# A change to a kernel

A Trainium2 kernel in raw Bass. Each change is traced through the code before it is run; then its result is given, and at the end why.

## The inputs

From the reference program:

~~~python
D_MODEL = 1024
BATCH = 1
SEQ = 256
DEPTH = 1
DEC_BATCH = 8
DEC_SEQ = 1
PAST_LEN = 256
PAGE_SIZE = 128
HEAD_DIM = 64
NSA_HEADS = 8
NSA_KV_HEADS = 2
NSA_GROUP = NSA_HEADS // NSA_KV_HEADS
CMP_BLOCK = 32
CMP_STRIDE = 16
CMP_HIDDEN = 256
SEL_BLOCK = 64
N_SEL = 8
WINDOW = 512
NSA_Q_BLOCK = 64
MOBA_HEADS = 8
MOBA_BLOCK = 256
MOBA_TOPK = 3
MOBA_Q_BLOCK = 32
N_EXPERTS = 32
TOP_K = 4
D_FF = D_MODEL
SWIGLU_LIMIT = 7.0
SWIGLU_ALPHA = 1.702
MOE_BLOCK = 128
ROPE_THETA = 10000.0
EPS = 1e-6
NEG = -1e30
POS_BIG = 1e30
kernel_name = 'nsa_moba_gated_hybrid_moe_step'
~~~

The reference program's inputs, by name, type and shape:

~~~text
x_prompt: float32 [1, 256, 1024]
x_sample: float32 [8, 1, 1024]
cache_nsa_cmp_k: float32 [20, 128, 2, 64]
cache_nsa_cmp_v: float32 [20, 128, 2, 64]
cache_nsa_sel_k: float32 [20, 128, 2, 64]
cache_nsa_sel_v: float32 [20, 128, 2, 64]
cache_nsa_win_k: float32 [8, 256, 2, 64]
cache_nsa_win_v: float32 [8, 256, 2, 64]
cache_moba_k: float32 [20, 128, 8, 64]
cache_moba_v: float32 [20, 128, 8, 64]
page_table: int32 [8, 2]
norm_attn: float32 [1024]
w_in: float32 [1024, 4888]
g_qa: float32 [64]
g_ka: float32 [3, 64]
g_kc: float32 [64]
cmp_pos_k: float32 [32, 64]
cmp_w1_k: float32 [2048, 256]
cmp_w2_k: float32 [256, 64]
cmp_pos_v: float32 [32, 64]
cmp_w1_v: float32 [2048, 256]
cmp_w2_v: float32 [256, 64]
g_qb: float32 [64]
g_kb: float32 [64]
w_up_a: float32 [512, 1024]
w_up_b: float32 [512, 1024]
w_out: float32 [1024, 1024]
norm_ffn: float32 [1024]
w_router: float32 [1024, 32]
b_router: float32 [32]
w_gu: float32 [32, 1024, 2048]
b_gu: float32 [32, 2048]
w_down: float32 [32, 1024, 1024]
b_down: float32 [32, 1024]
~~~

## The kernel

This version passes the check below. Parts that the changes do not touch are left out, as marked.

~~~python
from contextlib import ExitStack
import numpy as np
import concourse.bass as bass
from concourse import mybir
F32 = mybir.dt.float32
I32 = mybir.dt.int32
BF16 = mybir.dt.bfloat16
U32 = mybir.dt.uint32
ALU = mybir.AluOpType
ACT = mybir.ActivationFunctionType
X = mybir.AxisListType.X
P = 128
D = 1024
KC = D // P
SEQ = 256
DB = 8
TOK = SEQ + DB
# ... lines 18 to 26 left out
NC = 15
CST_R = 16
HID = 256
NEXP, TOPK = 32, 4
CAP = 64
ROUNDS = -(-TOK // CAP)
# ... lines 33 to 43 left out
def constants():
    p = np.arange(P)
    parts = {}
    parts["ident"] = np.eye(P)
    pos = np.zeros((P, NT))
    pos[:, 0], pos[:, 1], pos[:, 2] = p, p + P, SEQ
    half = HD // 2
# ... lines 51 to 60 left out
    b, h, br = r // 8, r % 8, p // 64
    parts["dec_cmp"] = np.where((np.arange(120) // NC)[None, :] == b[:, None], 0.0, BIG)
    hc = np.arange(24)
    parts["gate_sel"] = (hc // 3 == h[:, None]) & (hc % 3 == 1 + br[:, None])
    parts["gate_cmp"] = (hc // 3 == h[:, None]) & (hc % 3 == 0)
    parts["own_nsa"] = np.arange(8)[None, :] == b[:, None]
    q = p % 32
    parts["own_moba"] = (np.arange(8)[None, :] == (q // 2)[:, None]) & (q < 16)[:, None]
# ... lines 69 to 91 left out
    at, cols = {}, 0
    for name, a in parts.items():
        n = int(np.prod(a.shape[1:]))
        at[name] = (cols, a.shape[1:])
        cols += n
    packed = np.concatenate([np.asarray(a, np.float32).reshape(P, -1) for a in parts.values()], 1)
    return at, np.ascontiguousarray(packed, dtype=np.float32)
def build(nc, t, const_at, const_w):
    ctx = ExitStack()
    with ctx:
        total = 53200
        arena = ctx.enter_context(nc.sbuf_tensor("arena", [P, total], F32))
        banks = ctx.enter_context(nc.psum_tensor("banks", [P, 8, 512], F32))
        def sem(name):
            return ctx.enter_context(nc.semaphore(name))
        dve_chain, chained = sem("dve_chain"), [0]
# ... lines 108 to 112 left out
        def at(offset, *dims):
            n = int(np.prod(dims))
            assert offset + n <= total, (offset, n)
            v = arena[:, offset:offset + n]
            if len(dims) == 1:
                return v
            names = "abcd"[:len(dims)]
            return v.rearrange(f"p ({' '.join(names)}) -> p {' '.join(names)}",
                               **{k: d for k, d in zip(names[1:], dims[1:])})
# ... lines 122 to 132 left out
        xnT = take(KC, TOK)
# ... lines 134 to 137 left out
        qaT, qbT, kbT = take(4, TOK), take(4, TOK), take(4, TOK)
        ksT, kwT = take(TOK), take(TOK)
# ... lines 140 to 142 left out
        out_at = region(2 * 4 * TOK)
        k_at = region(19 * P * 2)
        d_at = region(2 * 9 * 256 + 2 * 540)
        assert taken[0] <= total, taken[0]
        def const(name):
            c, shape = const_at[name]
            v = cst[:, c:c + int(np.prod(shape))]
            if len(shape) == 2:
                v = v.rearrange("p (a b) -> p a b", b=shape[1])
            return v
        ident, cos, sin = const("ident"), const("cos"), const("sin")
        causal, ones = const("causal"), const("ones")
# ... lines 155 to 173 left out
        ring_in = [sem(f"ring_in{s}") for s in range(RING)]
# ... lines 175 to 206 left out
        const_in, vec_in = sem("const_in"), sem("vec_in")
        pages_in = sem("pages_in")
        stored, store_count = {}, {}
        def store(eng, dst, src, group):
            if group not in stored:
                stored[group], store_count[group] = sem(f"stored_{group}"), 0
# ... lines 213 to 217 left out
        square_out = at(d_at + 4608, D)
        eps, sumsq, rstd = small[:, 8:9], small[:, 0:3], small[:, 4:7]
        x_in, gain_in, n_root, n_scaled, n_turned = [sem(f"n_x{i}") for i in range(NT)], sem("n_gain"), sem("n_root"), sem("n_scaled"), sem("n_turned")
        n_sq, n_kept, n_clear, n_gains = sem("n_sq"), [sem(f"n_kept{i}") for i in range(NT)], sem("n_clear"), sem("n_gains")
        proj_done, tile_out, dec_out, ss_done = sem("proj_done"), sem("p_tile_out"), sem("p_dec_out"), sem("p_ss")
        root_done, rope_done, v_copied = sem("p_root"), sem("p_rope"), sem("p_vcopied")
        p_turned, p_copied = sem("p_turned"), sem("p_copied")
        cache_in = sem("cache_in")
# ... lines 226 to 233 left out
        K_CMP, K_WIN, Q_A, Q_B, K_B, V_B = range(6)
# ... lines 235 to 240 left out
        turned_to = {Q_A: qaT, Q_B: qbT, K_B: kbT}
        stores = {K_CMP: [("k_c", 0, 0), ("v_c", 128, 1), ("k_s", 256, 2), ("v_s", 384, 3)], K_WIN: [("k_w", 0, 0), ("v_w", 128, 1)]}
        for n in (K_CMP, K_WIN, K_B, V_B):
            stored[n], store_count[n] = sem(f"stored_{n}"), 0
        cmp_rows = [at(d_at + 2304 * i, 9, NSA_G, 2 * HD) for i in range(2)]
        c_turned, c_out = sem("c_turned"), [sem("c_copied_act"), sem("c_copied_dve")]
        hid_done, h_chain, bent, h_ready = sem("hid_done"), sem("h_chain"), sem("bent"), sem("h_ready")
        packed_done, rows_out, c_ms, c_root, c_normed = sem("packed_done"), sem("rows_out"), sem("c_ms"), sem("c_root"), sem("c_normed")
        c_final, c_kept, c_zero, small_in, prompt_in = sem("c_final"), sem("c_kept"), sem("c_zero"), sem("small_in"), sem("prompt_in")
        rT = [at(k_at + 2432 * i, 19, P) for i in range(2)]
        vcZ, vc_rows = at(k_at + 4096, 4, P), at(k_at + 4608, 2, P)
        pre, cube, bend = ([at(d_at + 1080 * a + 270 * i, 270) for i in range(4)] for a in range(3))
        hidden = [at(d_at + 3240 + 540 * i, 2, NSA_G, 9 * NC) for i in range(2)]
        kc_rows = at(d_at + 4320, 2, P)
# ... lines 255 to 260 stand in the diff
        q_nsa, q_cmp, q_moba = at(blk_at, 576), at(blk_at + 576, 64), at(blk_at + 640, 4, 272)
        p_nsa, p_moba, p_cmp = at(blk_at + 1728, 257), at(blk_at + 1988, 257), at(blk_at + 2248, 120)
        pT_nsa, pT_new, pT_moba = at(blk_at + 2368, 2, 152), at(blk_at + 2672, 152), at(blk_at + 2824, 2, 88)
        pT_mnew, pT_cmp = at(blk_at + 3000, 88), at(blk_at + 3088, 88)
        own_new = at(blk_at + 3176, 2, 8)
        soft = at(blk_at + 3192, 24)
# ... lines 267 to 269 left out
        q_spread, k_turned, k_out, qk_done = sem("q_spread"), sem("k_turned"), [sem("k_out_act"), sem("k_out_dve")], sem("qk_done")
        gate_e, gate_done, gate_rows, d_min, d_exp = (sem("d_" + x) for x in ("ge", "gd", "gr", "min", "exp"))
        d_prob, d_turned, d_kept, pv_done, o_out, o_turned, o_kept = (sem("d_" + x) for x in ("prob", "turned", "kept", "pv", "oout", "oturned", "okept"))
        units = [("moba", j, 0) for j in range(4)] + [("nsa", j, i) for j in range(4) for i in range(2)]
        UNITS = len(units)
        def blocks_of(unit):
            kind, j, i = unit
            if kind == "moba":
                return [(0, kbT[:, j, :], P, 0), (1, kbT[:, j, :], 2 * P, P)]
            n = P * (i + 1)
            return [(i, ksT, n, 0), (i, kwT, n, n)]
# ... lines 281 to 286 left out
        sig = at(d_at, 16, TOK)
        cmp_s, cmp_p, cmp_pT = at(d_at + 4224, 2, 2, 60), at(d_at + 4544, 2, 2, P), at(d_at + 5056, 4, P)
        cmp_min, cmp_sum = at(d_at + 4464, 4, 4), at(d_at + 4480, 4, 4)
        mins = [at(d_at + 4496 + 4 * a, 4) for a in range(2)]
        sums = [at(d_at + 4504 + 4 * a, 4) for a in range(2)]
        s_done, a_min, a_exp, a_scaled, a_turned = (sem("a_" + x) for x in ("s", "min", "exp", "scaled", "turned"))
        a_kept, a_pv, a_out, cmp_sem, cmp_exp = [sem("a_kept_act"), sem("a_kept_dve")], sem("a_pv"), sem("a_out"), sem("cmp_sem"), sem("cmp_exp")
        cmp_read, cmp_ready, cmp_T, cmp_kept = sem("cmp_read"), sem("cmp_ready"), sem("cmp_T"), sem("cmp_kept")
        g_done, g_sig, up_done, up_scaled, merged, out_done, out_added, h_in = (sem("m_" + x) for x in ("g", "sig", "up", "scaled", "merged", "out", "added", "h"))
# ... lines 296 to 309 left out
        bias_in, bias_split, bias_left = sem("bias_in"), sem("bias_split"), sem("bias_left")
        bias = at(m_at, 3 * D)
        bias_parts = at(m_at + 3 * D, 3 * D // 2).bitcast(BF16)
        SPLIT = 3 * NEXP
        T0, T_CMP, T_HID, T_W2 = 0, 2, 4, 6
        S_NSA, S_MOBA, S_CMP = 4, 5, 6
# ... lines 316 to 327 left out
        def dense_loads(sp):
# ... lines 329 to 337 left out
            for name, src in (("s_k_w", "cache_nsa_win_k"), ("s_v_w", "cache_nsa_win_v")):
                store(sp, t[name][:, 0:SEQ].rearrange("b s h d -> b (s h d)"), t[src].rearrange("b s h d -> b (s h d)"), "windows")
# ... lines 340 to 358 left out
            sp.dma_start(h[0:DB, 2, :], t["x_sample"].rearrange("a b d -> (a b) d")).then_inc(h_in, 16)
# ... lines 360 to 365 left out
        def compress_pool(pool):
            pool.wait_ge(rope_done, 5)
            for i in range(2):
                nc.gpsimd.memset(rT[i][:, 18, :], 0.0).then_inc(c_zero, 1)
            pool.wait_ge(p_turned, 11)
            pool.wait_ge(v_copied, 3)
            for n in (K_CMP, K_WIN, K_B):
# ... lines 373 to 378 stand in the diff
            nc.gpsimd.memset(cmp_p, 0.0).then_inc(cmp_exp, 1)
            pool.wait_ge(pv_done, 2)
            nc.gpsimd.memset(xn2[:, 2, :], 0.0).then_inc(r_clear, 1)
            nc.gpsimd.memset(logits, 0.0).then_inc(r_clear, 1)
            nc.gpsimd.memset(top8, 0.0).then_inc(r_clear, 1)
            nc.gpsimd.memset(chosen, 0.0).then_inc(r_clear, 1)
# ... lines 385 to 410 left out
        def compress_pe(pe):
# ... lines 412 to 414 left out
            for job in range(20):
                if job >= 4:
                    pe.wait_ge(c_out[job % 2], job // 2 - 1)
                if job < 2:
                    mm = nc.tensor.transpose(banks[:, job % 4, 0:CST_R], pos_rows[job][0:CST_R, :], ident[0:CST_R, 0:CST_R])
                else:
# ... lines 421 to 423 left out
                    for g in range(NSA_G):
                        mm = nc.tensor.transpose(banks[:, job % 4, P * g:P * g + P], cmp_rows[i][:, q, g], ident)
# ... lines 426 to 439 left out
        def turn_keys(pe, b):
# ... lines 441 to 444 left out
            for k in range(3):
                job = 3 * b + k
                if job >= 4:
                    pe.wait_ge(k_out[job % 2], job // 2 - 1)
                for i in range(4):
                    c = [P * i, 512 + 512 * (i % 2) + P * (i // 2), 512 + 512 * (i % 2) + P * (2 + i // 2)][k]
                    mm = nc.tensor.transpose(banks[:, job % 4, P * i:P * i + P], rows[:, c:c + P], ident)
                mm.then_inc(k_turned, 1)
        def cached_scores(pe, b):
# ... lines 454 to 469 stand in the diff
                n = rows // NC
                for g in range(NSA_G):
                    for m in range(2):
                        mm = nc.tensor.matmul(banks[0:rows, 6 + i, P * part + HD * g:P * part + HD * g + HD],
                                              hidden[i][:, m, g, NC * s0:NC * (s0 + n)], w2[i][:, m, :], start=(m == 0), stop=(m == 1))
            mm.then_inc(packed_done, 1)
        def gate_tile(pe, f):
# ... lines 477 to 480 left out
            w = slot(GATES + f // 4, KC)
            for c in range(KC):
                mm = nc.tensor.matmul(banks[:, B_GATE, 0:TOK], w[:, c, P * (f % 4):P * (f % 4) + P], xnT[:, c, :], start=(c == 0), stop=(c == KC - 1))
            mm.then_inc(g_done, 1)
        def attend_pe(pe):
            turn_keys(pe, 0)
# ... lines 487 to 493 stand in the diff
            for j in range(4):
# ... lines 495 to 500 stand in the diff
            pe.wait_ge(c_normed, 1)
            for part, rows, _ in pieces:
                mm = nc.tensor.transpose(banks[:, 7, NC * part:NC * part + rows], kc_rows[0:rows, part, :], ident[0:rows, 0:rows])
            mm.then_inc(c_final, 1)
            for b in range(3, DB):
                cached_scores(pe, b)
                if b + 2 < DB:
                    turn_keys(pe, b + 2)
            pe.wait_ge(c_kept, 2)
            nc.tensor.matmul(banks[0:64, S_CMP, 0:120], q_cmp, kcT[:, NC:NC + 120], start=True, stop=True)
            pe.wait_ge(gate_done, 1)
            nc.tensor.matmul(banks[:, S_CMP, 128:152], const("req_rows")[0:DB, :], sig_nsa[0:DB, 2, :], start=True, stop=True).then_inc(gate_rows, 1)
# ... lines 513 to 521 left out
            def unit_scores(u):
# ... lines 523 to 526 left out
                q = (qbT if units[u][0] == "moba" else qaT)[:, units[u][1], :]
                for i, keys, n, c in blocks_of(units[u]):
                    for x in range(2):
                        half = slice(64 * x, 64 * x + 64)
                        mm = nc.tensor.matmul(banks[:, 2 * (u % 2) + x, c:c + n], q[half, P * i:P * i + P], keys[half, 0:n], start=True, stop=True)
                mm.then_inc(s_done, 1)
            def turn_probs(u):
# ... lines 534 to 536 left out
                for x in range(2):
# ... lines 538 to 540 left out
                    for i, _, n, c in blocks_of(units[u]):
                        for k in range(n // P):
                            mm = nc.tensor.transpose(banks[:, B_T + x, P * tile:P * tile + P], prob[u % 2][x][:, c + P * k:c + P * k + P], ident)
                            tile += 1
                    mm.then_inc(a_turned, 1)
            def unit_values(u):
# ... lines 547 to 555 left out
                if kind == "moba":
                    for i, _, n, _ in blocks_of(units[u]):
                        for k in range(n // P):
                            for x in range(2):
                                mm = nc.tensor.matmul(bank[x][:, P * i:P * i + P], v_moba[:, k, P * j + 64 * x:P * j + 64 * x + 64],
                                                      probT[u % 2][x][:, P * tile:P * tile + P], start=(k == 0), stop=(k == n // P - 1),
                                                      tile_position=(0, 64 * x))
                            tile += 1
                else:
                    for v in (v_sel, v_win):
                        for k in range(i + 1):
                            for x in range(2):
                                nc.tensor.matmul(bank[x][:, P * i:P * i + P], v[:, k, 64 * x:64 * x + 64], probT[u % 2][x][:, P * tile:P * tile + P],
                                                 start=(tile == 0), stop=False, tile_position=(0, 64 * x))
                            tile += 1
                    for x in range(2):
                        mm = nc.tensor.matmul(bank[x][:, P * i:P * i + P], vcZ[:, j, 64 * x:64 * x + 64], cmp_pT[:, 2 * x + i, :],
                                              start=False, stop=True, tile_position=(0, 64 * x))
                mm.then_inc(a_pv, 1)
            def turn_cached_probs():
                pe.wait_ge(a_min, 4 * UNITS)
                for i, (src, new) in enumerate(((p_nsa, own_new[:, 0, :]), (p_moba, own_new[:, 1, :]))):
                    pe.wait_ge(d_prob, i + 1)
                    for k in range(2):
                        nc.tensor.transpose(banks[:, i, P * k:P * k + P], src[:, P * k:P * k + P], ident)
                    nc.tensor.transpose(banks[0:8, i, 256:384], new, ident).then_inc(d_turned, 1)
                pe.wait_ge(d_prob, 3)
                nc.tensor.transpose(banks[0:120, 2, 0:64], p_cmp[0:64, :], ident[0:64, 0:64]).then_inc(d_turned, 1)
# ... lines 584 to 587 left out
            for n in range(4):
                mm = nc.tensor.transpose(banks[:, B_PV, P * n:P * n + P], cmp_p[:, n // 2, n % 2, :], ident)
# ... lines 590 to 602 left out
            for half in range(2):
# ... lines 604 to 607 left out
                rows = [cached_rows(VALUES + b // 2, b % 2) for b in range(DB)]
                for term in range(3):
                    for b in batches:
                        row, w = 32 * (b % 4), 8 * b
                        lhsT, rhs = ((pT_mnew[0:DB, w:w + 32], v_moba[0:DB, 2, :]) if term == 0 else
                                     (pT_moba[:, term - 1, w:w + 32], rows[b][:, 512 * term:512 * term + 512]))
                        nc.tensor.matmul(banks[row:row + 32, 4 + half, :], lhsT, rhs, start=(term == 0), stop=(term == 2), tile_position=(0, row))
                if half == 0:
                    pe.wait_ge(a_out, 8)
                for term in range(7):
                    for b in batches:
                        row, w = 32 * (b % 4), 8 * b
                        br, k = divmod(term, 3)
                        if term == 6:
                            lhsT, rhs = pT_cmp[0:120, w:w + 32], vc_rows[0:120, 1, :]
                        elif k == 0:
                            lhsT, rhs = pT_new[0:DB, 64 * br + w:64 * br + w + 32], (v_sel, v_win)[br][0:DB, 2, :]
                        else:
                            lhsT, rhs = pT_nsa[:, k - 1, 64 * br + w:64 * br + w + 32], rows[b][:, 256 * br + P * (k - 1):256 * br + P * k]
                        mm = nc.tensor.matmul(banks[row:row + 32, B_PV, P * half:P * half + P], lhsT, rhs, start=(term == 0), stop=(term == 6), tile_position=(0, row))
# ... lines 628 to 630 left out
            for n in range(2):
                nc.tensor.transpose(banks[:, 0, P * n:P * n + P], o_nsa[:, n, :], ident)
            for n in range(2):
                for j in range(4):
                    mm = nc.tensor.transpose(banks[:, 1 + n, P * j:P * j + P], o_moba[:, n, P * j:P * j + P], ident)
            mm.then_inc(o_turned, 1)
            gate_tile(pe, 15)
        def merge_pe(pe):
            pe.wait_ge(o_kept, 3)
            pe.wait_ge(g_sig, 16)
            for m in range(KC):
                for x, (o, n) in enumerate(((oaT, UP_A), (obT, UP_B))):
# ... lines 643 to 647 left out
                    for j in range(4):
                        mm = nc.tensor.matmul(banks[:, 4 + 2 * (m % 2) + x, 0:TOK], w[:, j, P * m:P * m + P], o[:, j, :], start=(j == 0), stop=(j == 3))
# ... lines 650 to 664 left out
        def attend_act(act):
# ... lines 666 to 673 left out
            for i, (dst, src, rows) in enumerate(((p_nsa, banks[:, S_NSA, 0:257], P), (p_moba, banks[:, S_MOBA, 0:257], P), (p_cmp[0:64, :], p_cmp[0:64, :], 64))):
                act.wait_ge(d_min, i + 1)
                nc.scalar.activation(dst, src, ACT.Exp, scale=-1.0, bias=soft[0:rows, i:i + 1], accum_out=soft[0:rows, 4 + i:5 + i]).then_inc(d_exp, 1)
# ... lines 677 to 679 left out
            def gate(f):
                act.wait_ge(g_done, f + 1)
                nc.scalar.activation(sig[:, f, :], banks[:, B_GATE, 0:TOK], ACT.Tanh, scale=0.5).then_inc(g_sig, 1)
# ... lines 683 to 712 left out
            for j in range(4):
                for x in range(2):
                    half = slice(64 * x, 64 * x + 64)
                    src = banks[half, 1:3, P * j + 2 * j + x:P * j + 2 * j + x + 97:32]
                    last = nc.scalar.copy(obT[half, j, SEQ:TOK].rearrange("p (n b) -> p n b", n=2), src)
            last.then_inc(o_kept, 1)
# ... lines 719 to 732 stand in the diff
            settle(nc.vector.tensor_scalar(flat, flat, 1.0, None, ALU.add))
            nc.vector.reciprocal(flat, flat).then_inc(gate_done, 1)
            for k in range(4):
                dve.wait_ge(hid_done, k + 1)
                bank = banks[:, 4 + k, :]
                settle(nc.vector.tensor_scalar(pre[k], bank[:, 0:270], bank[:, 270:271], None, ALU.add))
# ... lines 739 to 741 left out
        def attend_dve(dve):
# ... lines 743 to 752 left out
                for part, rows, _ in pieces:
                    nc.vector.tensor_scalar(dst[0:rows, part, :], banks[0:rows, 6 + i, P * part:P * part + P], 0.5, None, ALU.mult).then_inc(rows_out, 1)
            dve.wait_ge(rows_out, 4)
            x = kc_rows.rearrange("p a (g d) -> p (a g) d", d=HD)
            sq = kc_sq.rearrange("p (a d) -> p a d", d=HD)
# ... lines 758 to 763 stand in the diff
            settle(nc.vector.tensor_tensor(x, x, kc_ss.unsqueeze(2).broadcast_to([P, 4, HD]), ALU.mult))
            nc.vector.tensor_tensor(x, x, head_gain[:, 6, :].unsqueeze(1).broadcast_to([P, 4, HD]), ALU.mult).then_inc(c_normed, 1)
            dve.wait_ge(c_final, 1)
            nc.vector.tensor_copy(vcZ.rearrange("p a b -> p (a b)"), banks[:, 6, :]).then_inc(c_kept, 1)
            copy_keys(dve, nc.vector.tensor_copy, range(9, 24, 2))
            dve.wait_ge(qk_done, DB)
            for i in range(2):
                nc.vector.tensor_reduce(soft[:, i:i + 1], banks[:, S_NSA + i, 0:257], X, ALU.min).then_inc(d_min, 1)
            dve.wait_ge(gate_rows, 1)
            nc.vector.tensor_tensor_reduce(p_cmp[0:64, :], banks[0:64, S_CMP, 0:120], const("dec_cmp")[0:64, :], 1.0, 3e38,
                                           ALU.add, ALU.min, soft[0:64, 2:3]).then_inc(d_min, 1)
            nc.vector.tensor_tensor_reduce(o_nsa[:, 0, 0:24], banks[:, S_CMP, 128:152], const("gate_sel"), 1.0, 0.0, ALU.mult, ALU.add, soft[:, 8:9])
            settle(nc.vector.tensor_tensor_reduce(o_nsa[0:64, 1, 0:24], banks[0:64, S_CMP, 128:152], const("gate_cmp")[0:64, :], 1.0, 0.0, ALU.mult, ALU.add, soft[0:64, 10:11]))
            def compressed():
                dve.wait_ge(cmp_sem, 1)
                for g in range(2):
                    for i in range(2):
                        nc.vector.tensor_tensor(cmp_s[:, g, i, :].rearrange("p (j c) -> p j c", c=NC), banks[:, 2 + g, 60 * i:60 * i + 60].rearrange("p (j c) -> p j c", c=NC),
                                                const("cmp_out")[:, i, :].unsqueeze(1).broadcast_to([P, 4, NC]), ALU.add).then_inc(cmp_read, 1)
# ... lines 783 to 786 left out
            def compressed_rest():
                s = cmp_s.rearrange("p a b (j c) -> p (a b) j c", c=NC)
                dve.wait_ge(cmp_exp, 3)
                for i in range(2):
                    v = cmp_s[:, :, i, :].rearrange("p g (j c) -> p g j c", c=NC)
                    last = nc.vector.tensor_tensor(v, v, const("cmp_in")[:, i, :].unsqueeze(1).unsqueeze(1).broadcast_to([P, 2, 4, NC]), ALU.mult)
                settle(last)
# ... lines 794 to 798 left out
                for g in range(2):
                    last = nc.vector.tensor_tensor(cmp_sum[:, 2 * g:2 * g + 2, :], cmp_sum[:, 2 * g:2 * g + 2, :], gates[:, 0:2, g, :, 0], ALU.mult)
                settle(last)
                for g in range(2):
                    for i in range(2):
                        last = nc.vector.tensor_tensor(cmp_p[:, g, i, :].rearrange("p (j c) -> p j c", c=32)[:, :, 0:NC], cmp_s[:, g, i, :].rearrange("p (j c) -> p j c", c=NC),
                                                       cmp_sum[:, 2 * g + i, :].unsqueeze(2).broadcast_to([P, 4, NC]), ALU.mult)
                last.then_inc(cmp_ready, 1)
# ... lines 807 to 826 left out
            def unit_out(u):
                kind, j, i = units[u]
                if closes(units[u]):
                    dve.wait_ge(a_pv, u + 1)
                    nc.vector.tensor_copy((obT if kind == "moba" else oaT)[:, j, 0:SEQ], banks[:, B_PV, 0:SEQ]).then_inc(a_out, 1)
# ... lines 832 to 835 left out
            for i, (p, rows, cols) in enumerate(((p_nsa, P, 257), (p_moba, P, 257), (p_cmp, 64, 120))):
                dve.wait_ge(d_exp, i + 1)
                weight = soft[0:rows, 4 + i:5 + i]
                settle(nc.vector.reciprocal(weight, weight))
                if i != 1:
                    settle(nc.vector.tensor_tensor(weight, weight, soft[0:rows, 8 + i:9 + i], ALU.mult))
                scaled = nc.vector.tensor_scalar(p[0:rows, :], p[0:rows, :], weight, None, ALU.mult)
                if i < 2:
                    settle(scaled)
                    scaled = nc.vector.tensor_scalar(own_new[:, i, :], const(("own_nsa", "own_moba")[i]), p[:, 256:257], None, ALU.mult)
# ... lines 846 to 864 left out
            for g in range(2):
                half = slice(64 * g, 64 * g + 64)
                src = banks[half, 0, 0:256].rearrange("p (b x) -> p b x", x=32)[:, :, 4 * g:4 * g + 4]
                nc.vector.tensor_copy(oaT[half, :, SEQ:TOK].rearrange("p j b -> p b j"), src).then_inc(o_kept, 1)
        def merge_dve(dve):
            dve.wait_ge(g_sig, 16)
            for m in range(KC):
                for x in range(2):
                    dve.wait_ge(up_done, 2 * m + x + 1)
                    s = sig[:, 8 * x + m, :]
                    nc.vector.scalar_tensor_tensor(s, s, 1.0, banks[:, 4 + 2 * (m % 2) + x, 0:TOK], ALU.add, ALU.mult).then_inc(up_scaled, 1)
# ... lines 876 to 878 left out
        n_items = TOK * TOPK // CAP
# ... lines 880 to 893 left out
        old_up, old_prob, old_sig, old_merged, old_xT = Region(out_at, k_at), Region(k_at, d_at), Region(d_at + KC * TOK, total), Region(d_at, d_at + KC * TOK), Region(moe_at, blk_at)
# ... lines 895 to 905 left out
        acc = old_up.take(KC, TOK)
        TAIL = 64 + DB
        tail_rows = xn2[:, 2, :]
        tail_parts = old_bias.take_bf16(P, D)
        triple, by_expert, many = old_bias.take(2, NT, 3 * NEXP), old_bias.take(2, TOK), old_bias.take(NT, P)
        by_expert_parts = old_bias.take_bf16(P, 2 * TOK)
# ... lines 912 to 914 left out
        selT, past = old_bias.take(TOK), old_bias.take(4)
        xg, xgT, gate = old_o.take(512), old_o.take(4, P), old_o.take(512)
        hT = at(moe_at, KC, TOK)
# ... lines 918 to 923 left out
        S = {n: sem("e_" + n) for n in names}
        r_in, r_clear, r_folded, h_done, h_turned, h_kept = (sem("r_" + x) for x in ("in", "clear", "folded", "hdone", "hturned", "hkept"))
        r_sq, r_mean, r_root, r_inv, r_gained, r_scaled = (sem("r_" + x) for x in ("sq", "mean", "root", "inv", "gained", "scaled"))
        r_logits, r_chosen, r_ranked, r_shifted, r_exp, r_counted = (sem("r_" + x) for x in ("logits", "chosen", "ranked", "shifted", "exp", "counted"))
        r_cast, r_left, r_tail_cast, r_tail_left, r_copied = sem("r_cast"), sem("r_left"), sem("r_tail_cast"), sem("r_tail_left"), sem("r_copied")
        h_ss, h_mean, h_root, h_inv = small[:, 32:36], small[:, 36:37], small[:, 40:43], small[:, 44:47]
        BG, BU, BX, BT, BA, BY, BS = 0, 1, 2, 3, 4, 5, 6
        l_tripled, l_turned, l_wanted, l_found, l_listed, l_read = (sem("l_" + x) for x in ("tripled", "turned", "wanted", "found", "listed", "read"))
        f_turned, f_added, o_past = sem("f_turned"), sem("f_added"), sem("o_past")
        t_scat, t_added = sem("t_scat"), sem("t_added")
        LAST_TILES, LAST_BANKS = (0, 2, 1), (0, 1, 2, 3, 4, 6)
        y_store_count = 16 * 5
        stored["y"] = sem("stored_y")
# ... lines 937 to 941 left out
        def gather(pe, q):
# ... lines 943 to 946 left out
            for i in range(2):
                for part in range(3):
                    for x in range(2):
                        nc.tensor.matmul(banks[64 * x:64 * x + 64, BX, :], sel[:, i, :], x_parts[:, i, part, 512 * x:512 * x + 512],
                                         start=(i == 0 and part == 0), stop=False, tile_position=(0, 64 * x))
            for x in range(2):
                mm = nc.tensor.matmul(banks[64 * x:64 * x + 64, BX, :], sel_tail[0:TAIL, :], tail_parts[0:TAIL, 512 * x:512 * x + 512],
                                      start=False, stop=True, tile_position=(0, 64 * x))
            mm.then_inc(S["gathered"], 1)
        def gather_first(pe):
            pe.wait_ge(S["sel"], 1)
            pe.wait_ge(r_scaled, NT)
            for i in range(NT):
                r = ROWS[i]
                for x in range(2):
                    mm = nc.tensor.matmul(banks[64 * x:64 * x + 64, BX, :], sel_rows[0:r, i, :], xn2[0:r, i, 512 * x:512 * x + 512],
                                          start=(i == 0), stop=(i == NT - 1), tile_position=(0, 64 * x))
            mm.then_inc(S["gathered"], 1)
        def turn_rows(pe, q):
            pe.wait_ge(S["xkept"], q + 1)
            for k in range(4):
                first = 2 * P * (k // 2) + k % 2
                mm = nc.tensor.transpose(banks[:, BT, P * k:P * k + P], xg[:, first:first + 2 * P - 1:2], ident)
# ... lines 970 to 973 left out
        def scatter(pe, pair, passes):
            pe.wait_ge(S["ykept"], 2 * passes)
            pe.wait_ge(S["stkept"], 2 * pair + 2)
            for c in range(4):
# ... lines 978 to 982 left out
                for x in range(2):
                    mm = nc.tensor.matmul(out[:, x, 0:TOK], y[:, 512 * x + P * c:512 * x + P * c + P], selT, start=True, stop=True)
                mm.then_inc(S["scat"], 1)
        def gate_up(pe, q, place, half, scattered=None, between=None, where=None):
# ... lines 987 to 989 left out
            for b in range(2):
                for x in range(2):
                    nc.tensor.matmul(banks[64 * x:64 * x + 64, BG + b, :], pick[0:SPLIT, 64 * half:64 * half + CAP], bias_parts[0:SPLIT, D * b + 512 * x:D * b + 512 * x + 512],
                                     start=True, stop=False, tile_position=(0, 64 * x))
# ... lines 994 to 1053 left out
        def down(pe, q, place, half, picks=pick, product=aT, where=None):
# ... lines 1055 to 1094 left out
        def keep_out(act, q, half, scattered, items=None):
# ... lines 1096 to 1102 left out
        def select(position):
            for i in range(2):
                nc.vector.tensor_scalar(sel[:, i, :], const("iota")[:, 0:CAP], position(i), None, ALU.is_equal)
            nc.vector.tensor_scalar(sel_tail[0:TAIL, :], const("iota")[0:TAIL, 0:CAP], position(2)[0:TAIL], None, ALU.is_equal).then_inc(S["sel"], 1)
# ... lines 1107 to 1119 left out
        def select_by_slot(dve, pair, slot_number, items=None):
# ... lines 1121 to 1125 left out
            nc.vector.tensor_scalar(selT, banks[:, BT, 0:TOK], slot_number, None, ALU.is_equal).then_inc(S["stkept"], 1)
            dve.wait_ge(S["stkept"], 2 * pair + 1)
            nc.vector.tensor_tensor(selT, banks[:, BA, 0:TOK], selT, ALU.mult).then_inc(S["stkept"], 1)
        def add(dve, pair):
            for c in range(4):
                dve.wait_ge(S["scat"], 4 * pair + c + 1)
                v = acc[:, c:c + 5:4, :]
                nc.vector.tensor_tensor(v, scatter_banks(c)[:, :, 0:TOK], v, ALU.add).then_inc(S["added"], 1)
# ... lines 1134 to 1152 left out
        LAST = PASSES - 1
# ... lines 1154 to 1204 left out
        def route_act(act):
# ... lines 1206 to 1229 left out
            for q in (1, 2):
                act.wait_ge(r_scaled, 1)
                nc.scalar.copy(tail_rows[32 * q:32 * q + DB, :], tail_rows[0:DB, :]).then_inc(r_copied, 1)
# ... lines 1233 to 1251 left out
        def route_dve(dve):
# ... lines 1253 to 1285 left out
            for j in range(4):
                last = nc.vector.tensor_copy(quarters[0:DB, 256 * j:256 * j + 256], banks[32 * j:32 * j + DB, 4, 0:256])
            settle(last)
            nc.vector.scalar_tensor_tensor(h[0:DB, 2, :], quarters[0:DB, :], 0.5, h[0:DB, 2, :], ALU.mult, ALU.add).then_inc(h_done, 1)
# ... lines 1290 to 1313 left out
        def experts_sp(sp):
# ... lines 1315 to 1336 left out
            last = sp.value_load(order_i[0:1, LAST:LAST + 1], min_val=0, max_val=NEXP - 1)
# ... lines 1338 to 1358 left out
        def experts_pe(pe):
# ... lines 1360 to 1371 left out
            def lists(c):
                if c == 1:
                    pe.wait_ge(l_wanted, 1)
                    nc.tensor.matmul(banks[:, 7, 0:1], const("before"), over[:, 1:2], start=True, stop=True).then_inc(l_found, 1)
                if c == 3:
                    pe.wait_ge(l_wanted, 2)
                    nc.tensor.matmul(banks[:, 7, 1:2], const("before"), over[:, 3:4], start=True, stop=True)
# ... lines 1379 to 1401 left out
            nc.tensor.matmul(banks[:, 7, 32:48], const("over_base"), over_hot, start=True, stop=True).then_inc(l_found, 1)
# ... lines 1403 to 1540 left out
        def experts_dve(dve):
            ranks = lambda q: (lambda i: rank_of[:, i, bass.ds(q, 1)])
            expert = lambda q: expert_at[0:SPLIT, bass.ds(q, 1)]
            def lists():
                dve.wait_ge(l_found, 2)
                settle(nc.vector.tensor_copy(lst[:, 0:4], banks[:, 7, 1:5]))
                nc.vector.tensor_scalar(over_hot, const("iota")[:, 0:16], lst[:, 0:1], over[:, 3:4], ALU.is_equal, ALU.mult).then_inc(l_wanted, 1)
# ... lines 1548 to 1560 left out
                for i in range(NT):
                    last = nc.vector.scalar_tensor_tensor(rank_of[:, i, :], swap, moved[:, i:i + 1], rank_of[:, i, :], ALU.mult, ALU.add)
# ... lines 1563 to 1577 left out
            for i in range(NT):
                r = ROWS[i]
                last = nc.vector.tensor_scalar(sel_rows[0:r, i, :], const("iota")[0:r, 0:CAP], rank[0:r, i, 0:1], None, ALU.is_equal)
            last.then_inc(S["sel"], 1)
            picked(const("expert_of")[0:SPLIT, 0:1], 0)
            picked(const("expert_of")[0:SPLIT, 1:2], 1)
            for i in range(NT):
                last = nc.vector.tensor_copy(many[:, i, :].rearrange("p (k e) -> p k e", k=4), chosen[:, i, :].unsqueeze(1).broadcast_to([P, 4, NEXP]))
            last.then_inc(r_counted, 1)
            for q in (1, 2):
                last = nc.vector.tensor_copy(rank[32 * q:32 * q + DB, 2, :], rank[0:DB, 2, :])
# ... lines 1589 to 1593 left out
            nc.vector.tensor_tensor(over[:, 1:2], over[:, 0:1], const("swappable")[:, 0:1], ALU.mult).then_inc(l_wanted, 1)
# ... lines 1595 to 1611 left out
            for x, table in enumerate((rank, weight)):
                for i in range(NT):
                    last = nc.vector.tensor_copy(triple[:, x, i, :].rearrange("p (k e) -> p k e", k=3), table[:, i, :].unsqueeze(1).broadcast_to([P, 3, NEXP]))
            last.then_inc(l_tripled, 1)
# ... lines 1616 to 1618 left out
            for x in range(2):
                last = nc.vector.tensor_copy(by_expert[0:SPLIT, x, :], banks[0:SPLIT, 5 + x, 0:TOK])
# ... lines 1621 to 1676 left out
            with dve.If(n > 0):
                with dve.Fori(0, n_items) as k:
                    with dve.If(n > k):
                        m = k + PASSES
                        e = listed_expert(dve, k)
                        for i in range(NT):
                            last = nc.vector.tensor_scalar(past[:, i:i + 1], rank[:, i, bass.ds(e, 1)], over_base[:, bass.ds(k, 1)], None, ALU.subtract)
                        last.then_inc(o_past, 1)
# ... lines 1685 to 1693 left out
        with nc.Block() as block:
            @block.sync
            def _(sp):
                for i in range(2):
                    sp.dma_start(x[:, i, :], t["x_prompt"][0, P * i:P * i + P, :]).then_inc(x_in[i], 16)
                    if i == 0:
                        sp.dma_start(gain, t["norm_attn"].partition_broadcast(P)).then_inc(gain_in, 16)
                        sp.dma_start(cst, t["const"]).then_inc(const_in, 16)
                sp.dma_start(x[0:DB, 2, :], t["x_sample"].rearrange("a b d -> (a b) d")).then_inc(x_in[2], 16)
# ... lines 1703 to 1746 left out
            def _(pe):
# ... lines 1748 to 1788 left out
                def turn(n):
                    pe.wait_ge(rope_done, n + 1)
                    row = raw[n % 4]
                    for k in range(jobs_of[n]):
# ... lines 1793 to 1796 left out
                        if n in (K_CMP, K_WIN):
                            c0 = 256 if n == K_CMP else 0
# ... lines 1799 to 1801 left out
                        elif k < 2:
                            for j in range(2):
                                for i in range(2):
                                    c0 = P * (2 * k + j)
# ... lines 1806 to 1818 left out
            def _(act):
# ... lines 1820 to 1830 left out
                def evacuate(n):
# ... lines 1832 to 1854 left out
                    if n == K_CMP:
                        nc.scalar.copy(v_sel[0:DB, 2, :], bank[96:96 + DB, 0:P]).then_inc(dec_out, 1)
                    if n == K_WIN:
                        nc.scalar.copy(v_win[0:DB, 2, :], bank[32:32 + DB, 0:P]).then_inc(dec_out, 1)
                        nc.scalar.copy(g_nsa[0:DB, 2, :], bank[64:64 + DB, 0:24]).then_inc(dec_out, 1)
                    if n == V_B:
                        for j in range(4):
                            nc.scalar.copy(v_moba[0:DB, 2, P * j:P * j + P], bank[32 * j:32 * j + DB, 0:P]).then_inc(dec_out, 1)
# ... lines 1863 to 1865 left out
                def copies(n):
                    for k in range(jobs_of[n]):
# ... lines 1868 to 1870 left out
                        if n in (K_CMP, K_WIN):
                            dst, j = (ksT, 2) if n == K_CMP else (kwT, 0)
                            nc.scalar.copy(dst[:, 0:SEQ], bank[:, 0:SEQ])
                            nc.scalar.copy(dst[:, SEQ:TOK], bank[:, 256 + 32 * j:256 + 32 * j + DB]).then_inc(p_copied, 1)
                        elif k < 2:
                            nc.scalar.copy(turned_to[n][:, 2 * k:2 * k + 2, 0:SEQ], bank.rearrange("p (j c) -> p j c", j=2)).then_inc(p_copied, 1)
                        else:
                            nc.scalar.copy(turned_to[n][:, :, SEQ:TOK], bank[:, 0:P].rearrange("p (j b) -> p j b", j=4)[:, :, 0:DB]).then_inc(p_copied, 1)
# ... lines 1879 to 1903 left out
            def _(dve):
# ... lines 1905 to 1916 left out
                for dst in (xdT[:, :, 0:DB], xnT[:, :, SEQ:TOK]):
                    nc.vector.tensor_copy(dst, banks[:, 6, 0:KC * DB].rearrange("p (c b) -> p c b", c=KC)).then_inc(n_kept[2], 1)
# ... lines 1919 to 1929 left out
                for n in range(5):
# ... lines 1931 to 1941 left out
                    if n in segs:
                        for c0, g, rows in segs[n]:
# ... lines 1944 to 1959 left out
                            last = nc.vector.tensor_tensor(b, cb, sb, ALU.add)
                            if c0 != segs[n][-1][0]:
                                settle(last)
                    else:
# ... lines 1964 to 1971 left out
                        last = nc.vector.tensor_tensor(row, xcos, xsin, ALU.add)
                    last.then_inc(rope_done, 1)
# ... lines 1974 to 2003 left out
~~~

## The check

Each version is built for the chip and then run in the instruction-level simulator with its race detector on. The run must end, and the outputs must be finite and agree with the reference within bounds. A version can fail by a data race, a semaphore race, a deadlock, NaN or inf, wrong values, a read of memory that it has not written, or a refusal by the build. The simulator fills memory that was never written with NaN and refuses most reads of bytes that still belong to an earlier tile.

## Change 1, to the kernel above

~~~diff
--- before.py
+++ after.py
@@ -255,6 +255,8 @@
         w2 = [at(d_at + 4608 + 128 * i, 2, HD) for i in range(2)]
         pos_rows = [at(d_at + 4864 + P * i, P) for i in range(2)]
         kc_sq, kc_ss = at(d_at + 5120, 2 * P), at(d_at + 5376, 4)
+        q_own = at(d_at + 5384, 4, 32)
+        own_done, own_summed = sem("own_done"), sem("own_summed")
         pieces = [(0, NC, 0), (1, 120, 9 - 8)]
         GELU_C = float(np.sqrt(2.0 / np.pi))
         oaT, obT = at(out_at, 4, TOK), at(out_at + 4 * TOK, 4, TOK)
@@ -373,6 +375,7 @@
                 pool.wait_ge(stored[n], store_count[n])
             nc.gpsimd.memset(at(blk_at, 1728), 0.0).then_inc(q_spread, 1)
             nc.gpsimd.memset(at(blk_at + 2368, 808), 0.0).then_inc(q_spread, 1)
+            nc.gpsimd.memset(q_own, 0.0).then_inc(q_spread, 1)
             pool.wait_ge(c_turned, 20)
             nc.gpsimd.memset(kc_rows, 0.0).then_inc(c_zero, 1)
             pool.wait_ge(c_final, 2)
@@ -454,16 +457,19 @@
             for e in range(2):
                 pe.wait_ge(k_out[e], (3 * b + 3 + 1 - e) // 2)
             keys = kT[b % 2]
-            for c0, c1, new in ((0, 256, False), (256, 257, True)):
-                for br in range(2):
-                    rhs = (ksT, kwT)[br][:, SEQ + b:SEQ + b + 1] if new else keys[:, 256 * br:256 * br + 256]
-                    nc.tensor.matmul(banks[64 * br:64 * br + 64, S_NSA, c0:c1], q_nsa[:, 64 * b:64 * b + 64], rhs,
-                                     start=(b == 0 and not new), stop=(b == DB - 1), skip_group_check=True)
-                for j in range(4):
-                    rhs = kbT[:, j, SEQ + b:SEQ + b + 1] if new else keys[:, 512 + 256 * j:768 + 256 * j]
-                    mm = nc.tensor.matmul(banks[32 * j:32 * j + 32, S_MOBA, c0:c1], q_moba[:, j, 32 * b:32 * b + 32], rhs,
-                                          start=(b == 0 and not new), stop=(b == DB - 1), skip_group_check=True, tile_position=(0, 32 * j))
+            for br in range(2):
+                nc.tensor.matmul(banks[64 * br:64 * br + 64, S_NSA, 0:256], q_nsa[:, 64 * b:64 * b + 64], keys[:, 256 * br:256 * br + 256],
+                                 start=(b == 0), stop=(b == DB - 1), skip_group_check=True)
+            for j in range(4):
+                mm = nc.tensor.matmul(banks[32 * j:32 * j + 32, S_MOBA, 0:256], q_moba[:, j, 32 * b:32 * b + 32], keys[:, 512 + 256 * j:768 + 256 * j],
+                                      start=(b == 0), stop=(b == DB - 1), skip_group_check=True, tile_position=(0, 32 * j))
             mm.then_inc(qk_done, 1)
+        def own_scores(pe):
+            for br in range(2):
+                nc.tensor.matmul(banks[64 * br:64 * br + 64, 7, 256:256 + DB], q_cmp, (ksT, kwT)[br][:, SEQ:TOK], start=True, stop=True)
+            for j in range(4):
+                mm = nc.tensor.matmul(banks[32 * j:32 * j + 32, 7, 264:264 + DB], q_own[:, j, :], kbT[:, j, SEQ:TOK], start=True, stop=True, tile_position=(0, 32 * j))
+            mm.then_inc(own_done, 1)
         def packed(pe, i):
             pe.wait_ge(h_ready, 4 * (i + 1))
             for part, rows, s0 in pieces:
@@ -487,7 +493,8 @@
             turn_keys(pe, 1)
             packed(pe, 0)
             packed(pe, 1)
-            pe.wait_ge(q_spread, 3)
+            pe.wait_ge(q_spread, 4)
+            own_scores(pe)
             cached_scores(pe, 0)
             turn_keys(pe, 2)
             pe.wait_ge(rows_out, 4)
@@ -495,6 +502,9 @@
                 mm = nc.tensor.matmul(banks[:, 6, P * j:P * j + P], const("spread")[0:NC, j, :], vc_rows[0:NC, 0, :], start=True, stop=True)
             mm.then_inc(c_final, 1)
             cached_scores(pe, 1)
+            pe.wait_ge(own_summed, 2)
+            for i in range(2):
+                nc.tensor.matmul(banks[:, S_NSA + i, 256:257], ident, soft[:, 16 + i:17 + i], start=False, stop=True, skip_group_check=True)
             turn_keys(pe, 3)
             cached_scores(pe, 2)
             turn_keys(pe, 4)
@@ -719,14 +729,15 @@
             gate(15)
         def compress_dve(dve):
             copy_rows(dve, nc.vector.tensor_copy, 1)
-            dve.wait_ge(q_spread, 2)
+            dve.wait_ge(q_spread, 3)
             dve.wait_ge(p_copied, 11)
             for g in range(2):
                 half = slice(64 * g, 64 * g + 64)
                 src = qaT[half, :, SEQ:TOK].rearrange("p j b -> p b j")
                 nc.vector.tensor_copy(q_nsa[half, :].rearrange("p (b x) -> p b x", x=72)[:, :, 4 * g:4 * g + 4], src)
                 nc.vector.tensor_copy(q_cmp[half, :].rearrange("p (b x) -> p b x", x=8)[:, :, 4 * g:4 * g + 4], src)
-                last = nc.vector.tensor_copy(q_moba[half].rearrange("p j (b x) -> p j b x", x=34)[:, :, :, g], qbT[half, :, SEQ:TOK])
+                nc.vector.tensor_copy(q_moba[half].rearrange("p j (b x) -> p j b x", x=34)[:, :, :, g], qbT[half, :, SEQ:TOK])
+                last = nc.vector.tensor_copy(q_own[half, :, 0:16].rearrange("p j (b x) -> p j b x", x=2)[:, :, :, g], qbT[half, :, SEQ:TOK])
             last.then_inc(q_spread, 1)
             dve.wait_ge(gate_e, 1)
             flat = sig_nsa.rearrange("p a b -> p (a b)")
@@ -758,6 +769,10 @@
             settle(nc.vector.tensor_tensor(sq, x, x, ALU.mult))
             settle(nc.vector.tensor_reduce(kc_ss, sq, X, ALU.add))
             nc.vector.tensor_scalar(kc_ss, kc_ss, 1.0 / HD, EPS, ALU.mult, ALU.add).then_inc(c_ms, 1)
+            dve.wait_ge(own_done, 1)
+            for i in range(2):
+                nc.vector.tensor_tensor_reduce(own_new[:, i, :], banks[:, 7, 256 + DB * i:256 + DB * i + DB], const(("own_nsa", "own_moba")[i]), 1.0, 0.0,
+                                               ALU.mult, ALU.add, soft[:, 16 + i:17 + i]).then_inc(own_summed, 1)
             copy_keys(dve, nc.vector.tensor_copy, (7,))
             dve.wait_ge(c_root, 1)
             settle(nc.vector.reciprocal(kc_ss, kc_ss))
~~~

### Trace

1. The hunks in order.
 - Layout: `q_own` takes 128 columns from d_at+5384; semaphores `own_done` and `own_summed` are new.
 - Pool: a third memset that increments `q_spread`, over `q_own`.
 - `cached_scores`: the column-256 matmuls (`new=True`) go; columns 0:256 of banks 4 and 5 stay.
 - `own_scores`: matmuls into bank 7, columns 256:264 and 264:272, then `own_done`.
 - `attend_pe`: the `q_spread` wait is 4, and `own_scores` runs directly after `packed(pe, 1)`.
 - `attend_pe`: after `cached_scores(pe, 1)`, wait `own_summed` 2, then two identity matmuls into column 256 of banks 4 and 5.
 - `compress_dve`: waits `q_spread` 3, adds a copy into `q_own`.
 - `attend_dve`: waits `own_done`, then runs two reductions into `soft[:, 16:18]` with product output in `own_new`.

2. Space and overlap of `q_own`. It covers d_at+5384..5512. The region is 2*9*256 + 2*540 = 5688 columns, so it fits. `kc_sq` is 5120..5376 and `kc_ss` is 5376..5380, both below it. `hidden` ends at 4320 and `w2` and `pos_rows` end at 5120. `square_out` (4608..5632) belongs to the norm, and the pool memset follows `pool.wait_ge(rope_done, 5)` and `p_turned` 11, which depend on the normalised rows. `cmp_pT` (5056..5568) comes from probabilities much later on, after PE has passed `own_scores`. The overlap closes on the printed lines.

3. Semaphore `q_spread`. Pool gives 1, 2, 3; DVE waits for 3 and gives 4 on the last copy for g=1; PE waits for 4. Every printed wait was moved with the new count. The DVE increment cannot stand in for a pool one, because it follows the wait for 3. This closes.

4. Are the own-key operands right? `q_cmp` has 64 columns at 8b+4g+j, and `q_nsa` batch slice 64b holds the same columns 8b+4g+j, since its step is 72 = 64+8. `q_own` holds column 2b+g for b=0..7; the `q_moba` slice 32b had column 34b+g-32b = 2b+g. Columns 16..31 of `q_own` are zero from the memset. Row 64*br+8b+.. against eight keys keeps key b through `own_nsa`; `own_moba` keeps key q//2 and is zero for q>=16. The sums equal the removed scores. Each reduction has one PSUM input and one SBUF constant, which is legal on DVE.

5. Accumulation bits at column 256. For b=0 each bank-4 half and each bank-5 quadrant is started with `start=True` over columns 0:256. By the Trainium skill's PSUM page that clears the whole bank's bits in the written quadrants, column 256 included. The identity matmul after b=1 with `start=False` finds clear bits and overwrites. Later b=2..7 matmuls write only 0:256 with start=False, so they neither clear nor add to column 256. DVE reads 0:257 only after `qk_done` 8, which follows on PE. Values are right.

6. Is there a cycle? PE waits for `own_summed` 2 before `turn_keys(pe, 3)`. DVE needs `rows_out` 4 (its own), then `own_done`, which PE gives before `cached_scores(pe, 0)`. `cached_scores(pe, 1)` needs `k_out[1]` at 3, i.e. jobs 1, 3, 5. Job 7 is copied by the later `copy_keys(..., (7,))`, and it is needed only by `cached_scores(pe, 2)`: (6+3+0)//2 = 4, after the new wait. The copies of jobs 1, 3, 5 are in lines left out, but the printed 7 follows them. No cycle is seen.

7. `soft` has 24 columns, so 16 and 17 are inside it; the reduction writes all 128 rows before PE reads them under `own_summed` 2. `own_new` is rewritten later on DVE, long after and with settled work between. Nothing here fails.

8. Bank 7 next. `packed(pe, 1)` writes `banks[0:rows, 6 + i, P * part + ...]` with i=1: bank 7, rows 0:15 at columns 0:128 and rows 0:120 at columns 128:256. Its last matmul gives `packed_done` 2. DVE then reads the same bank in `tensor_scalar(dst[0:rows, part, :], banks[0:rows, 6 + i, P * part:...], 0.5, ...)`, two reads that bring `rows_out` from 2 to 4. Is PE held off bank 7 during them?

9. The PE stream after `packed(pe, 1)` is `pe.wait_ge(q_spread, 4)`, then `own_scores(pe)`. The fourth `q_spread` comes from `compress_dve`, before the GELU work on `pre` that `packed` itself waited for through `h_ready`, so it is already met. The first printed wait for the row reads is `pe.wait_ge(rows_out, 4)`, which stands after `own_scores`, `cached_scores(pe, 0)` and `turn_keys(pe, 2)`. Thus PE writes bank 7, columns 256:272 on partitions 0..127, while DVE may be reading bank 7, columns 0:256 on partitions 0..119.

10. Do disjoint columns save it? The PSUM page says that a TensorE write and a VectorE read on one bank and quadrant at once raise `PSUM_COLLISION`, disjoint columns included, and that guarding must be by bank and quadrant. The quadrants all overlap: the part-1 read covers 0:120 and the four `q_own` outputs cover 0:128. The old order kept PE off bank 7 until the `c_normed` transposes, and off bank 6 until `rows_out` 4. No edge replaces that for the new write: `own_done` orders only the later DVE reductions.

11. The reverse direction is covered: the DVE reads of columns 256:272 follow `own_done`, PE has seen `own_summed` 2, and the next bank 7 writes wait for `c_normed`. The identity matmuls touch banks 4 and 5, which no other engine reads until `qk_done` 8. `turn_keys` stays in banks 0 to 3.

12. Weighing: values, counts, space and accumulation state agree. One fault stands: `own_scores` writes bank 7 with nothing ordering it against the DVE row reads of bank 7 released by `packed_done` 2. Both become ready at about the same moment, so the overlap is likely as well as unordered. The forecast is a PSUM bank conflict reported as a data race. The remaining doubt is whether the detector judges disjoint columns of one bank by the bank.

Verdict before the run: it fails with a data race (chance of passing: 17 in 100).

### Result

The version failed with a data race.

~~~text
PsumBankConflict: PSUM bank conflict (core 0): DVE READ(banks) and the earlier PE WRITE(banks) both use PSUM bank 7, partitions 0-31, and nothing orders them: the earlier instruction is PE instruction #482 and engine DVE is only synchronized with PE instructions through #479.
Prior Instruction I-2126 :  PE Matmult out=[dt.float32@banks_set+3848:[[4096, 32], [1, 8]]] in=[dt.float32@arena_set+38500:[[53200, 128], [1, 8]], dt.float32@arena_set+52387:[[53200, 128], [1, 32]]] start_tensor_calc=True stop_tensor_calc=True tile_size=(128, 32) tile_position=(0, 0) 
Current Instruction I-5671 : DVE TensorScalarPtr wait:S[packed_done]>=2 out=[dt.float32@arena_set+46747:[[53200, 15], [1, 128]]] in=[dt.float32@banks_set+3584:[[4096, 15], [1, 128]], 0.5] op0=AluOpType.mult reverse0=False op1=AluOpType.bypass reverse1=False apply_transpose=False is_tensor_scalar_addr=False is_scalar_tensor_tensor=False is_tensor_tensor_scan=False negate_second_output=False  update:S[rows_out]++1
~~~

## Trying a fix

Step 9 found this fault. PE #482 is the first `q_own` matmul: 3848 = 7*512+264. The DVE instruction, waiting on `packed_done` 2, reads bank 7 from 3584 into `vc_rows`. `own_scores` must follow the existing `rows_out` 4 wait.

~~~diff
--- before.py
+++ after.py
@@ -495,8 +495,8 @@
             packed(pe, 1)
             pe.wait_ge(q_spread, 4)
-            own_scores(pe)
             cached_scores(pe, 0)
             turn_keys(pe, 2)
             pe.wait_ge(rows_out, 4)
+            own_scores(pe)
             for j in range(4):
                 mm = nc.tensor.matmul(banks[:, 6, P * j:P * j + P], const("spread")[0:NC, j, :], vc_rows[0:NC, 0, :], start=True, stop=True)
~~~

Both bank 7 row reads increment `rows_out`, so the moved call starts after them. PE still gives `own_done` before it waits for `own_summed`, and DVE reaches `rows_out` 4 without it, so no cycle appears. Counts and space stay the same. A later bank 7 write waits for `c_normed`, after the DVE reductions. The remaining risk is a left-out user of the `q_own` or `soft` columns, or the column-256 accumulation, none of which the first run reached. Chance of passing: 86 in 100.

The patched version passed the check.

The run confirms the order and the absence of a cycle, which rested partly on left-out lines of `attend_dve`; it was not run on a chip. The patch cures the fault and keeps every part of the change, giving up only an `own_scores` that starts before the row reads end. In the forecast "none of which the first run reached" goes too far: PE #482 already reads `q_own`.

## Why change 1 failed

The deciding rule, from the Trainium skill's PSUM page, counts bank and quadrant, not columns. Before the change PE's next write to bank 7 was the transposes behind `c_normed`, which DVE gives after both row reads, so these lines were protected. The page reports collisions for such pairs at disjoint columns too, with wrong data read.

On a chip. A chip would be harmed wherever the two overlap, which is likely here; not run.

The trace in hindsight. Steps 8 to 10 decided it. Step 6 is false where it says of job 7's copy that "it is needed only by `cached_scores(pe, 2)`". In `turn_keys(pe, 3)` job 11 waits for `k_out[1]` at 11//2-1 = 4, which is that copy too, and does so first. Both waits stand after the new `own_summed` wait, so the conclusion holds. Step 6 also rested on left-out lines for the copies of jobs 1, 3 and 5. Step 12's doubt is settled: the detector reports bank 7, partitions 0-31, although the columns are disjoint. The patched version's pass supports steps 4 to 6 on values, column 256 and the absence of a cycle in the simulator.

To carry over. When new matmuls are put into free columns of a PSUM bank, check that they are ordered against every other engine's reads and writes of that bank and quadrant, earlier and later, not only those of the same columns.
